# A change to a kernel

A Trainium2 kernel in Tile. Each change is traced through the code before it is run; then its result is given, and at the end why.

## The inputs

From the reference program:

~~~python
D_MODEL = 1024
BATCH = 1
SEQ = 512
DEPTH = 2
CHUNK = 64
Q_BLOCK = 128
N_HEADS = 4
HEAD_DIM = 128
BRANCH_W = N_HEADS * HEAD_DIM
RET_DK = HEAD_DIM
RET_DV = HEAD_DIM
GLA_DK = HEAD_DIM // 2
GLA_DV = HEAD_DIM
GLA_LOWRANK = 16
GLA_TAU = 16.0
FOX_D = HEAD_DIM
N_BRANCH = 3
D_FF = 2816
CONV_W = 3
ROPE_BASE = 10000.0
EPS = 1e-6
IN_SPLITS = (
    N_HEADS * RET_DK, N_HEADS * RET_DK, N_HEADS * RET_DV, N_HEADS * RET_DV,
    N_HEADS * GLA_DK, N_HEADS * GLA_DK, N_HEADS * GLA_DV, GLA_LOWRANK, N_HEADS * GLA_DV,
    N_HEADS * FOX_D, N_HEADS * FOX_D, N_HEADS * FOX_D, N_HEADS,
)
IN_W = sum(IN_SPLITS)
kernel_name = 'hybrid_ret_gla_fox_adaln_convffn'
F32 = jnp.float32
_drawn_inputs = setup_inputs
def setup_inputs(seed: int = 0) -> dict:
    key = jax.random.key(seed)
    ks = jax.random.split(key, 24)
    def nrm(k, shape, scale):
        return jax.random.normal(k, shape, F32) * scale
    L, D = DEPTH, D_MODEL
    return {
        'x': nrm(ks[0], (BATCH, SEQ, D), 1.0),
        'c': nrm(ks[1], (BATCH, D), 1.0),
        'norm1_g': 1.0 + nrm(ks[2], (L, D), 0.02),
        'norm2_g': 1.0 + nrm(ks[3], (L, D), 0.02),
        'w_ada': nrm(ks[4], (L, D, 6 * D), 0.5 * D ** -0.5),
        'b_ada': nrm(ks[5], (L, 6 * D), 0.02),
        'w_in': nrm(ks[6], (L, D, IN_W), D ** -0.5),
        'w_gla_a2': nrm(ks[7], (L, GLA_LOWRANK, N_HEADS * GLA_DK), GLA_LOWRANK ** -0.5),
        'b_gla_a': nrm(ks[8], (L, N_HEADS * GLA_DK), 0.1),
        'b_fox_f': 1.0 + nrm(ks[9], (L, N_HEADS), 0.1),
        'ret_norm_g': 1.0 + nrm(ks[10], (L, N_HEADS * RET_DV), 0.02),
        'gla_norm_g': 1.0 + nrm(ks[11], (L, GLA_DV), 0.02),
        'q_norm_g': 1.0 + nrm(ks[12], (L, FOX_D), 0.02),
        'k_norm_g': 1.0 + nrm(ks[13], (L, FOX_D), 0.02),
        'w_br': nrm(ks[14], (L, N_BRANCH, BRANCH_W, D), BRANCH_W ** -0.5),
        'w_mg': nrm(ks[15], (L, D, N_BRANCH * D), D ** -0.5),
        'b_mg': nrm(ks[16], (L, N_BRANCH * D), 0.02),
        'w_o': nrm(ks[17], (L, D, D), D ** -0.5),
        'w_up': nrm(ks[18], (L, D, 2 * D_FF), D ** -0.5),
        'w_conv': nrm(ks[19], (L, CONV_W, D_FF), CONV_W ** -0.5),
        'b_conv': nrm(ks[20], (L, D_FF), 0.02),
        'w_down': nrm(ks[21], (L, D_FF, D), D_FF ** -0.5),
    }
def setup_inputs(seed=0):
    import zlib
    import numpy as np
    out = dict(_drawn_inputs(seed))
    spreads = {}
    factors = {'norm1_g': 5.813,
     'norm2_g': 6.748,
     'b_gla_a': 7.698,
     'b_fox_f': 8.0,
     'ret_norm_g': 8.0,
     'gla_norm_g': 8.0,
     'q_norm_g': 8.0,
     'k_norm_g': 8.0,
     'b_mg': 8.0,
     'b_conv': 8.0}
    for name, (base, spread) in spreads.items():
        noise = np.random.default_rng([zlib.crc32(name.encode()), seed]).standard_normal(out[name].shape)
        drawn = base * np.exp(spread * noise) if base else spread * noise
        out[name] = jnp.asarray(drawn.astype(out[name].dtype))
    for name, factor in factors.items():
        out[name] = (out[name] * factor).astype(out[name].dtype)
    return out
~~~

## The kernel

This version passes the check below.

~~~python
from contextlib import ExitStack
import concourse.bass as bass
import concourse.tile as tile
from concourse import mybir
from concourse._compat import with_exitstack
F32 = mybir.dt.float32
F32R = mybir.dt.float32r
BF16 = mybir.dt.bfloat16
AF = mybir.ActivationFunctionType
ALU = mybir.AluOpType
AX = mybir.AxisListType
E_ = ("e", 0)
P0 = ("p", 0)
P1 = ("p", 1)
P2 = ("p", 2)
L = 2
GB0 = 8
NA = 3
D = 1024
S = 512
NH = 4
HD = 128
DFF = 2816
KD = D // 128
KFF = DFF // 128
NB = S // 128
EPS = 1e-6
GKW = 276
UW = 1024
PC = {}
_o = 0
for _n, _w in (("g1", 8), ("g2", 8), ("bada", 48), ("bmg", 24), ("cw0", 22), ("cw1", 22), ("cw2", 22),
               ("cb", 22), ("retg", 4), ("glag", 1), ("qg", 1), ("kg", 1), ("foxb", 1)):
    PC[_n] = (_o, _w)
    _o += _w
NP = _o
CC = {}
_o = 0
for _n, _w in (("ident", 128), ("suf", 128), ("mask", 128), ("ind", 2),
               ("eps", 1), ("heps", 1), ("one", 1), ("mhalf", 1)):
    CC[_n] = (_o, _w)
    _o += _w
NC = _o
@with_exitstack
def tile_hybrid_layers(ctx: ExitStack, tc: tile.TileContext, xT, cvec, wall, wada, par, a2, cst, tabs, out):
    nc = tc.nc
    PS = bass.MemoryType.PSUM
    const = ctx.enter_context(tc.tile_pool(name="const", bufs=1))
    slots = ctx.enter_context(tc.tile_pool(name="slots", bufs=NSLOT))
    wr_p = ctx.enter_context(tc.tile_pool(name="wr", bufs=4))
    wh_p = ctx.enter_context(tc.tile_pool(name="wh", bufs=4))
    wl_p = ctx.enter_context(tc.tile_pool(name="wl", bufs=4))
    sm_p = ctx.enter_context(tc.tile_pool(name="sm", bufs=2))
    psm = ctx.enter_context(tc.tile_pool(name="psm", bufs=8 - NA, space=PS))
    psa = ctx.enter_context(tc.tile_pool(name="psa", bufs=NA, space=PS))
    V, A, G, T, Q = nc.vector, nc.scalar, nc.gpsimd, nc.tensor, nc.sync
    def slot(nm, dt=F32):
        return slots.tile([128, S], dt, tag="slot", name=nm)
    def bm(nm="bm"):
        return psm.tile([128, S], F32, tag="m", name=nm)
    live = [0]
    def free(n=1):
        live[0] -= n
    def ba(nm="ba"):
        live[0] += 1
        return psa.tile([128, S], F32, tag="a", name=nm)
    C = const.tile([128, NC], F32, tag="cst", name="cst")
    def cc(n):
        o, w = CC[n]
        return C[:, o:o + w]
    P_l = [const.tile([128, NP], F32, tag=f"par{l}", name=f"par{l}") for l in range(L)]
    def pp(l, n, i=0, w=1):
        o, _ = PC[n]
        return P_l[l][:, o + i:o + i + w]
    mod = [const.tile([128, 48], F32, tag=f"mod{l}", name=f"mod{l}") for l in range(L)]
    der = [const.tile([128, 32], F32, tag=f"der{l}", name=f"der{l}") for l in range(L)]
    a2t = [const.tile([21, 256], F32, tag=f"a2{l}", name=f"a2{l}") for l in range(L)]
    cact = const.tile([128, D], F32, tag="cact", name="cact")
    crow = const.tile([1, D], F32, tag="crow", name="crow")
    ones = const.tile([128, 128], F32, tag="ones", name="ones")
    warm = const.tile([128, S], BF16, tag="warm", name="warm")
    x = [const.tile([128, S], F32, tag=f"x{k}", name=f"x{k}") for k in range(KD)]
    state = {"prep": 0, "dma": 0}
    raw, wgt = {}, {}
    NU = wall.shape[0]
    def dma_to(u):
        while state["dma"] < min(u, NU):
            i = state["dma"]
            raw[i] = wr_p.tile([128, UW], F32, tag="wr", name="wr")
            Q.dma_start(out=raw[i], in_=wall[i])
            state["dma"] += 1
    def prep_to(u):
        while state["prep"] < min(u, NU):
            i = state["prep"]
            dma_to(i + 1)
            hi = wh_p.tile([128, UW], F32R, tag="wh", name="wh")
            lo = wl_p.tile([128, UW], F32R, tag="wl", name="wl")
            r = raw.pop(i)
            A.copy(hi, r)
            V.tensor_tensor(lo, r, hi.bitcast(F32), op=ALU.subtract)
            wgt[i] = (hi, lo)
            state["prep"] += 1
    ada0 = {}
    ada_jobs = []
    ada_raw = []
    def ada_dma():
        if ada_jobs and not ada_raw:
            l, b, post = ada_jobs.pop(0)
            r = wr_p.tile([128, D], F32, tag="wr", name="ar")
            Q.dma_start(out=r, in_=wada[l * 48 + b])
            ada_raw.append((l, b, post, r))
    def ada_sum(l, b, r):
        V.scalar_tensor_tensor(out=r, in0=r, scalar=1.0, in1=cact, op0=ALU.mult, op1=ALU.mult,
                               accum_out=mod[l][:, b:b + 1])
    def ada_step():
        if ada_raw:
            l, b, post, r = ada_raw.pop(0)
            ada_sum(l, b, r)
            if post:
                post()
        ada_dma()
    def ada_need(l, sec):
        while any(j[:2] <= (l, sec * 8 + 7) for j in ada_raw + ada_jobs):
            ada_step()
    def ada_fin(l, sec, k0, k1):
        m = mod[l][:, sec * 8 + k0:sec * 8 + k1]
        b = pp(l, "bada", sec * 8 + k0, k1 - k0)
        if sec in (1, 4):
            V.scalar_tensor_tensor(out=m, in0=m, scalar=1.0, in1=b, op0=ALU.add, op1=ALU.add)
            V.tensor_tensor(m, m, pp(l, "g1" if sec == 1 else "g2", k0, k1 - k0), op=ALU.mult)
        else:
            V.tensor_tensor(m, m, b, op=ALU.add)
    for l in range(L):
        for sec in ((0, 1, 2, 3, 4, 5) if l else (2, 3, 4, 5)):
            for b in range(8):
                ada_jobs.append((l, sec * 8 + b, (lambda l=l, sec=sec: ada_fin(l, sec, 0, 8)) if b == 7 else None))
    def setup_layer(l):
        Q.dma_start(out=P_l[l], in_=par[l])
        Q.dma_start(out=a2t[l], in_=a2[l])
    def derive(l):
        d = der[l]
        V.tensor_scalar(d[:, 0:24], pp(l, "bmg", 0, 24), 0.5, None, op0=ALU.mult)
        V.tensor_scalar(d[:, 24:28], pp(l, "retg", 0, 4), 0.5, None, op0=ALU.mult)
        V.tensor_scalar(d[:, 28:29], pp(l, "glag"), 0.5, None, op0=ALU.mult)
        V.tensor_scalar(d[:, 29:30], pp(l, "qg"), float(HD) ** -0.5, None, op0=ALU.mult)
    pend = []
    active = []
    queue = []
    def flush():
        while pend:
            pend.pop(0)()
    def advance(kind):
        for g in list(active):
            t = g[1]
            if g[2] or t[0] != kind:
                continue
            if kind == "p" and live[0] + t[1] > NA:
                return
            if len(t) > 2 and not all(t[2]()):
                return
            g[2] = True
            g[1] = next(g[0], None)
            if g[1] is None:
                active.remove(g)
    def tick(n=1, fl=True):
        if fl:
            flush()
        for g in active:
            g[2] = False
        for _ in range(n):
            if queue and len(active) < 8 and tickcount[0] % rate[0] == 0:
                it = queue.pop(0)
                active.append([it, next(it), False])
        advance("e")
        advance("p")
        if ada_on[0] and tickcount[0] % 3 == 2:
            ada_step()
        tickcount[0] += 1
    tickcount = [0]
    rate = [1]
    ada_on = [True]
    def drain():
        flush()
        while active or queue:
            tick(1)
    def mm3(o, wh, wl, ah, al, first, last):
        T.matmul(o, lhsT=wh, rhs=ah, start=first, stop=False)
        T.matmul(o, lhsT=wh, rhs=al, start=False, stop=False)
        T.matmul(o, lhsT=wl, rhs=ah, start=False, stop=last)
    LA = 3
    cur = [0]
    hfree = {}
    def unit():
        u = cur[0]
        prep_to(u + 1)
        dma_to(u + LA)
        cur[0] += 1
        return wgt.pop(u)
    def ahead():
        prep_to(cur[0] + 2)
        dma_to(cur[0] + LA + 1)
    def col_block(act, evac, half=True, ticks=1):
        ahead()
        wh, wl = unit()
        o = bm()
        for kc in range(KD):
            sl = slice(kc * 128, kc * 128 + 128)
            mm3(o, wh[:, sl], wl[:, sl], act[kc][0], act[kc][1], kc == 0, kc == KD - 1)
            if kc == 3:
                tick(ticks)
        pend.append(lambda: evac(o))
        tick(ticks, False)
    HS = (slice(0, S // 2), slice(S // 2, S))
    FULL = slice(0, S)
    def square_acc(k, acc, ts=FULL):
        if k == 0:
            A.activation(acc[:, ts], x[k][:, ts], AF.Square)
        else:
            t = slot("sq")
            A.activation(t[:, ts], x[k][:, ts], AF.Square)
            V.tensor_tensor(acc[:, ts], acc[:, ts], t[:, ts], op=ALU.add)
    class Norm:
        def __init__(self, acc):
            self.acc = acc
            self.ps = bm("nrm")
            self.pb = bm("nrmb")
            self.rb = slot("rb")
            self.v = sm_p.tile([128, 4], F32, tag="v", name="v")
            self.r = sm_p.tile([128, 4], F32, tag="r", name="r")
        def sums(self, b0, b1):
            for b in range(b0, b1):
                T.matmul(self.ps[:, b:b + 1], lhsT=self.acc[:, b * 128:b * 128 + 128], rhs=ones[:, 0:1],
                         start=True, stop=True)
            v, r = self.v[:, b0:b1], self.r[:, b0:b1]
            V.tensor_scalar(v, self.ps[:, b0:b1], 1.0 / D, EPS, op0=ALU.mult, op1=ALU.add)
            G.tensor_tensor(r, v, cc("mhalf").to_broadcast([128, b1 - b0]), op=ALU.pow)
        def spread(self, b0, b1):
            for b in range(b0, b1):
                T.matmul(self.pb[:, b * 128:b * 128 + 128], lhsT=self.r[:, b:b + 1].to_broadcast([128, 128]),
                         rhs=cc("ident"), start=True, stop=True)
            ts = slice(b0 * 128, b1 * 128)
            A.copy(self.rb[:, ts], self.pb[:, ts])
    def h_alloc():
        return [(slot("hhi", F32R), slot("hlo", F32R)) for _ in range(KD)]
    def h_a(l, sec, k, rb, h, ts):
        Acol = mod[l][:, (sec + 1) * 8 + k:(sec + 1) * 8 + k + 1]
        Bcol = mod[l][:, sec * 8 + k:sec * 8 + k + 1]
        t = slot("ht")
        V.scalar_tensor_tensor(out=t[:, ts], in0=x[k][:, ts], scalar=Acol, in1=rb[:, ts], op0=ALU.mult, op1=ALU.mult)
        A.activation(h[k][0][:, ts], t[:, ts], AF.Identity, bias=Bcol)
        return t
    def h_b(l, sec, k, t, h, ts):
        Bcol = mod[l][:, sec * 8 + k:sec * 8 + k + 1]
        V.scalar_tensor_tensor(out=h[k][1][:, ts], in0=t[:, ts], scalar=Bcol, in1=h[k][0][:, ts].bitcast(F32),
                               op0=ALU.add, op1=ALU.subtract)
    def ada0_sums(kc):
        for i in range(2):
            part = sm_p.tile([128, 2], F32, tag="part", bufs=4, name="part")
            for q in range(2):
                r = ada0[kc, i, q]
                V.scalar_tensor_tensor(out=r, in0=r, scalar=1.0, in1=cact[:, q * S:q * S + S], op0=ALU.mult,
                                       op1=ALU.mult, accum_out=part[:, q:q + 1])
            m = mod[0][:, i * 8 + kc:i * 8 + kc + 1]
            G.tensor_tensor(m, part[:, 0:1], part[:, 1:2], op=ALU.add)
            G.tensor_tensor(m, m, pp(0, "bada", i * 8 + kc), op=ALU.add)
            if i:
                G.tensor_scalar(m, m, 1.0, None, op0=ALU.add)
                G.tensor_tensor(m, m, pp(0, "g1", kc), op=ALU.mult)
    def head_group(l, sec, nm, h, half):
        live[0] += NA
        GB = GB0 if not half else 6
        banks = [bm() for _ in range(GB - NA)] + [psa.tile([128, S], F32, tag="a", name="ga") for _ in range(NA)]
        got = {}
        def mms(kc, hf):
            ts = FULL if hf is None else HS[hf]
            for b in range(GB):
                f = kc * GB + b
                if f // 8 not in got:
                    ahead()
                    got[f // 8] = unit()
                wh, wl = got[f // 8]
                sl = slice((f % 8) * 128, (f % 8) * 128 + 128)
                o = banks[b][:, ts]
                st = kc == 0 and hf != 1
                sp = kc == KD - 1
                kw = {} if hf is None else {"skip_group_check": True}
                T.matmul(o, lhsT=wh[:, sl], rhs=h[kc][0][:, ts], start=st, stop=False, **kw)
                T.matmul(o, lhsT=wh[:, sl], rhs=h[kc][1][:, ts], start=False, stop=False, **kw)
                T.matmul(o, lhsT=wl[:, sl], rhs=h[kc][0][:, ts], start=False, stop=sp, **kw)
        if not half:
            ada0_sums(0)
            t = h_a(l, sec, 0, nm.rb, h, FULL)
            prep_to(1)
            ada0_sums(1)
            h_b(l, sec, 0, t, h, FULL)
            for kc in range(KD):
                if kc + 1 < KD:
                    t = h_a(l, sec, kc + 1, nm.rb, h, FULL)
                    if kc + 2 < KD:
                        ada0_sums(kc + 2)
                    h_b(l, sec, kc + 1, t, h, FULL)
                mms(kc, None)
        else:
            hq = [(1, 0), (2, 0), (3, 0), (0, 1), (1, 1)]
            for kc in range(2, KD):
                hq += [(kc + 2, 0)] * (kc + 2 < KD) + [(kc, 1)]
            hp = []
            def hc(n=1):
                for _ in range(n):
                    if hq:
                        kc, hf = hq.pop(0)
                        hp.append((kc, hf, h_a(l, sec, kc, nm.rb, h, HS[hf])))
                    if hp and (len(hp) > 1 or not hq):
                        kc, hf, t = hp.pop(0)
                        h_b(l, sec, kc, t, h, HS[hf])
            hc(2)
            mms(0, 0)
            nm.sums(2, 4)
            hc()
            mms(1, 0)
            nm.spread(2, 4)
            hc(2)
            mms(2, 0)
            for kc in range(KD):
                hc()
                mms(kc, 1)
                hc()
                if kc + 3 < KD:
                    mms(kc + 3, 0)
        return banks
    def tail_blocks(js, n, wof, act, upd, sq, acc, nxt):
        flush()
        os = {j: bm() for j in js}
        todo = {0: [], 1: []}
        for hf in (0, 1):
            for j in js:
                for kc in range(n):
                    def f(hf=hf, j=j, kc=kc):
                        wh, wl = wof(j, kc)
                        mm3(os[j][:, HS[hf]], wh, wl, act[kc][0][:, HS[hf]], act[kc][1][:, HS[hf]], kc == 0, kc == n - 1)
                        if kc == n - 1:
                            upd(j, os[j], HS[hf])
                            sq(j, acc, HS[hf])
                    todo[hf].append(f)
        for f in todo[0]:
            f()
        t = todo[1]
        for f in t[:7]:
            f()
        nm = Norm(acc)
        nm.sums(0, 2)
        for f in t[7:12]:
            f()
        nm.spread(0, 2)
        nxt(nm)
        for f in t[12:]:
            f()
        return nm
    def split(src, nm, scale=None):
        hi = slot(nm + "h", F32R)
        lo = slot(nm + "l", F32R)
        if scale is None:
            A.copy(hi, src)
            V.tensor_tensor(lo, src, hi.bitcast(F32), op=ALU.subtract)
        else:
            A.activation(hi, src, AF.Copy, scale=scale)
            V.scalar_tensor_tensor(out=lo, in0=src, scalar=scale, in1=hi.bitcast(F32), op0=ALU.mult, op1=ALU.subtract)
        return hi, lo
    def layer(l, nm, h):
        R = {}
        def qk_norm(i):
            raw_t = R["qk", i]
            sq = slot("qsq")
            yield E_
            A.activation(sq, raw_t, AF.Square)
            yield P1
            ps = ba("qn")
            T.matmul(ps, lhsT=ones, rhs=sq, start=True, stop=True)
            yield E_
            y, t, v = slot("qy"), sq, slot("qv")
            A.activation(y, ps, AF.Ln, bias=cc("eps"), scale=1.0 / HD)
            A.activation(v, ps, AF.Identity, bias=cc("heps"), scale=-0.5 / HD)
            A.activation(y, y, AF.Exp, scale=-0.5)
            V.tensor_tensor(t, y, y, op=ALU.mult)
            V.tensor_tensor(t, t, v, op=ALU.mult)
            free()
            V.scalar_tensor_tensor(out=y, in0=t, scalar=1.5, in1=y, op0=ALU.add, op1=ALU.mult)
            g = der[l][:, 29:30] if i < 4 else pp(l, "kg")
            V.scalar_tensor_tensor(out=raw_t, in0=raw_t, scalar=g, in1=y, op0=ALU.mult, op1=ALU.mult)
            R["qn", i] = True
        banks = head_group(l, 0, nm, h, l > 0)
        if l == 0:
            setup_layer(1)
            derive(1)
        def qk_evac(i):
            def f(o):
                R["qk", i] = slot("qk")
                if i % 2:
                    A.copy(R["qk", i], o)
                else:
                    V.tensor_copy(R["qk", i], o)
                queue.append(qk_norm(i))
            return f
        ahead()
        A.preload_act_table_set("natural_log_exp_and_others")
        for i, o in enumerate(banks):
            qk_evac(i)(o)
        free(NA)
        def tok_group(nunits, kper, width, evac):
            flush()
            os = [bm() for _ in range(NB)]
            k = 0
            for _ in range(nunits):
                ahead()
                wh, wl = unit()
                for kk in range(min(kper, KD - k)):
                    ws = slice(kk * width, kk * width + width)
                    for b in range(NB):
                        bs = slice(b * 128, b * 128 + 128)
                        o = os[b][:, 0:width]
                        T.matmul(o, lhsT=h[k][0][:, bs], rhs=wh[:, ws], start=k == 0, stop=False)
                        T.matmul(o, lhsT=h[k][0][:, bs], rhs=wl[:, ws], start=False, stop=False)
                        T.matmul(o, lhsT=h[k][1][:, bs], rhs=wh[:, ws], start=False, stop=k == KD - 1)
                    k += 1
                    if kk == 0:
                        tick()
                tick(1, False)
            for b in range(NB):
                pend.append(lambda b=b: evac(b, os[b]))
        def v_evac(nm):
            def f(b, o):
                R[nm, b] = slot(nm)
                if b % 2:
                    A.copy(R[nm, b], o)
                else:
                    V.tensor_copy(R[nm, b], o)
            return f
        def gk_evac(b, o):
            if b == 0:
                R["gk"] = [slot("gk"), slot("gk")]
                R["sml"] = sm_p.tile([128, NB, 20], F32, tag="sml", name="sml")
            A.copy(R["gk"][b // 2][:, (b % 2) * 256:(b % 2) * 256 + 256], o[:, 0:256])
            V.tensor_copy(R["sml"][:, b, :], o[:, 256:276])
            if b == NB - 1:
                queue.append(gates_item())
                queue.append(la_item(0))
                queue.append(la_item(1))
                for hh in range(NH):
                    for ib in range(NB):
                        queue.append(fox_item(hh, ib))
        def gates_item():
            yield P1
            ps = ba("smT")
            for b in range(NB):
                T.transpose(ps[0:20, b * 128:b * 128 + 128], in_=R["sml"][:, b, :], identity=cc("ident"))
            yield E_
            gl = slot("glrT")
            R["glrT"] = gl
            V.memset(gl[0:32, :], 1.0)
            V.tensor_copy(gl[0:20, :], ps[0:20, :])
            free()
            e = slot("fe")
            m = slot("fm")
            fb = pp(l, "foxb")[0:4]
            A.activation(e[0:4], gl[0:4], AF.Abs, bias=fb)
            A.activation(e[0:4], e[0:4], AF.Exp, scale=-1.0)
            A.activation(e[0:4], e[0:4], AF.Ln, bias=cc("one")[0:4])
            V.tensor_scalar(m[0:4], gl[0:4], fb, 0.0, op0=ALU.add, op1=ALU.min)
            yield E_
            V.tensor_tensor(m[0:4], m[0:4], e[0:4], op=ALU.subtract)
            V.memset(e[0:4], 1.0)
            cum = slot("cum")
            V.tensor_tensor_scan(cum[0:4], e[0:4], m[0:4], 0.0, op0=ALU.mult, op1=ALU.add)
            yield P1
            pc = ba("cumc")
            for b in range(NB):
                T.transpose(pc[:, b * 4:b * 4 + 4], in_=cum[0:4, b * 128:b * 128 + 128],
                            identity=cc("ident")[0:4, 0:4])
            cb = [slot("cumb") for _ in range(NH)]
            for hh in range(NH):
                Q.dma_start(out=cb[hh], in_=cum[hh:hh + 1, None, :].to_broadcast([1, 128, S]))
            yield E_
            R["cumc"] = sm_p.tile([128, 16], F32, tag="cumc", name="cumc")
            V.tensor_copy(R["cumc"], pc[:, 0:16])
            free()
            R["cumb"] = cb
        R["la"] = [None, None]
        R["kd"] = [None, None]
        R["an"] = [None, None]
        def la_item(bp):
            yield ("p", 1, lambda: ["glrT" in R])
            ps = ba("la")
            for j in range(2):
                b = 2 * bp + j
                T.matmul(ps[:, j * 256:j * 256 + 256], lhsT=R["glrT"][0:21, b * 128:b * 128 + 128], rhs=a2t[l],
                         start=True, stop=True)
            yield E_
            e, la = slot("lae"), slot("la")
            A.activation(e, ps, AF.Abs)
            A.activation(e, e, AF.Exp, scale=-1.0)
            A.activation(e, e, AF.Ln, bias=cc("one"))
            V.tensor_scalar(la, ps, 0.0, None, op0=ALU.min)
            free()
            yield E_
            V.tensor_tensor(la, la, e, op=ALU.subtract)
            yield P2
            pS, pa = ba("laS"), ba("lan")
            for j in range(2):
                T.matmul(pS[:, j * 256:j * 256 + 256], lhsT=cc("suf"), rhs=la[:, j * 256:j * 256 + 256],
                         start=True, stop=True)
            for p in range(2):
                for j in range(2):
                    o = p * 4 + j * 2
                    T.matmul(pa[:, o:o + 2], lhsT=la[:, j * 256 + p * 128:j * 256 + p * 128 + 128], rhs=cc("ind"),
                             start=True, stop=True)
            yield E_
            A.activation(e, pS, AF.Exp, scale=1.0 / 16.0)
            an = sm_p.tile([128, 8], F32, tag=f"an{bp}", name="an")
            A.activation(an, pa[:, 0:8], AF.Exp, scale=1.0 / 16.0)
            R["an"][bp] = an
            free(2)
            yield E_
            V.tensor_tensor(e, e, R["gk"][bp], op=ALU.mult)
            R["kd"][bp] = e
        def fox_item(hh, ib):
            w = (ib + 1) * 128
            qn, kn = R["qk", hh], R["qk", 4 + hh]
            yield ("p", 1, lambda: [("qn", hh) in R, ("qn", 4 + hh) in R, "cumb" in R])
            ps = ba("fs")
            T.matmul(ps[:, 0:w], lhsT=qn[:, ib * 128:w], rhs=kn[:, 0:w], start=True, stop=True)
            yield E_
            lt = slot("fl")
            st = sm_p.tile([128, 3], F32, tag="fst", bufs=6, name="fst")
            V.scalar_tensor_tensor(out=lt[:, 0:w], in0=ps[:, 0:w], scalar=R["cumc"][:, ib * 4 + hh:ib * 4 + hh + 1],
                                   in1=R["cumb"][hh][:, 0:w], op0=ALU.add, op1=ALU.subtract)
            V.tensor_tensor(lt[:, w - 128:w], lt[:, w - 128:w], cc("mask"), op=ALU.add)
            V.tensor_reduce(st[:, 0:1], lt[:, 0:w], axis=AX.X, op=ALU.max, negate=True)
            free()
            A.activation(lt[:, 0:w], lt[:, 0:w], AF.Exp, bias=st[:, 0:1], accum_out=st[:, 1:2])
            yield E_
            V.reciprocal(st[:, 2:3], st[:, 1:2])
            V.tensor_scalar(lt[:, 0:w], lt[:, 0:w], st[:, 2:3], None, op0=ALU.mult)
            yield P1
            pt = ba("fT")
            for j in range(ib + 1):
                T.transpose(pt[:, j * 128:j * 128 + 128], in_=lt[:, j * 128:j * 128 + 128], identity=cc("ident"))
            yield E_
            pT = slot("fpT")
            A.copy(pT[:, 0:w], pt[:, 0:w])
            free()
            yield P0 if ib else P1
            if ib == 0:
                R["fo", hh] = ba("fo")
            po = R["fo", hh]
            for j in range(ib + 1):
                T.matmul(po[:, ib * 128:ib * 128 + 128], lhsT=R["fv", j][:, hh * 128:hh * 128 + 128],
                         rhs=pT[:, j * 128:j * 128 + 128], start=j == 0, stop=j == ib)
            if ib < NB - 1:
                return
            yield E_
            R["br", 2, hh] = split(po, "fb")
            free()
        def rot_evac(nm, i):
            def f(o):
                r = slot(nm)
                t = slot("rt")
                V.tensor_tensor(t[0:64], o[64:128], R["sin"][0:64], op=ALU.mult)
                V.tensor_tensor(t[64:128], o[0:64], R["sin"][64:128], op=ALU.mult)
                V.tensor_tensor(r, o, R["cos"], op=ALU.mult)
                V.tensor_tensor(r, r, t, op=ALU.add)
                R[nm, i] = r
            return f
        def gate_evac(nm, i):
            def f(o):
                g = slot(nm)
                A.activation(g, o, AF.Tanh, scale=0.5)
                V.scalar_tensor_tensor(out=g, in0=g, scalar=1.0, in1=o, op0=ALU.add, op1=ALU.mult)
                R[nm, i] = g
            return f
        def gq_evac(i):
            def f(o):
                R["gq", i] = slot("gq")
                A.activation(R["gq", i], o, AF.Copy, scale=0.125)
            return f
        R["st"] = {}
        def kv_item(p, half):
            yield ("p", 2, lambda: [R["kd"][half] is not None, ("gv", NB - 1) in R])
            pk = [ba("kv"), ba("kv")]
            for c in range(4):
                n = half * 4 + c
                b, p0 = n // 2, (n % 2) * 64
                for e in range(2):
                    co = (b % 2) * 256 + p * 128 + e * 64
                    T.matmul(pk[c % 2][e * 64:e * 64 + 64, c * 128:c * 128 + 128],
                             lhsT=R["kd"][half][p0:p0 + 64, co:co + 64],
                             rhs=R["gv", b][p0:p0 + 64, (2 * p + e) * 128:(2 * p + e) * 128 + 128],
                             start=True, stop=True)
            yield E_
            st = slot("st")
            R["st"][p, half] = st
            for c in range(4):
                n = half * 4 + c
                o = st[:, c * 128:c * 128 + 128]
                if n == 0:
                    V.tensor_copy(o, pk[0][:, 0:128])
                else:
                    pv = st[:, (c - 1) * 128:c * 128] if c else R["st"][p, half - 1][:, 384:512]
                    j = p * 4 + c
                    V.scalar_tensor_tensor(out=o, in0=pv, scalar=R["an"][half][:, j:j + 1],
                                           in1=pk[c % 2][:, c * 128:c * 128 + 128], op0=ALU.mult, op1=ALU.add)
            free(2)
            R["std", p, half] = True
        def head_out(br, hh, os, rs, mean, gain, gate):
            for b in range(NB):
                o = os[:, b * 128:b * 128 + 128]
                if mean is None:
                    V.tensor_scalar(o, o, rs[:, b:b + 1], None, op0=ALU.mult)
                else:
                    V.tensor_scalar(o, o, mean[:, b:b + 1], rs[:, b:b + 1], op0=ALU.add, op1=ALU.mult)
            yield P1
            pt = ba("oT")
            for b in range(NB):
                T.transpose(pt[:, b * 128:b * 128 + 128], in_=os[:, b * 128:b * 128 + 128], identity=cc("ident"))
            yield E_
            V.scalar_tensor_tensor(out=os, in0=pt, scalar=gain, in1=gate, op0=ALU.mult, op1=ALU.mult)
            free()
            yield E_
            R["br", br, hh] = split(os, "ob")
        def gla_item(hh):
            p, e = hh // 2, hh % 2
            yield ("p", 1, lambda: [("std", p, 1) in R, ("gq", p) in R])
            po = ba("go")
            for n in range(8):
                r0 = (n % 2) * 64
                T.matmul(po[r0:r0 + 64, (n // 2) * 128:(n // 2) * 128 + 128],
                         lhsT=R["gq", p][e * 64:e * 64 + 64, n * 64:n * 64 + 64],
                         rhs=R["st"][p, n // 4][e * 64:e * 64 + 64, (n % 4) * 128:(n % 4) * 128 + 128],
                         start=True, stop=True)
            yield E_
            os, dump = slot("gos"), slot("gsq")
            st = sm_p.tile([128, 8], F32, tag="gst", bufs=4, name="gst")
            for b in range(NB):
                A.activation(dump[:, b * 128:b * 128 + 128], po[:, b * 128:b * 128 + 128], AF.Square,
                             accum_out=st[:, b:b + 1])
            V.tensor_copy(os, po)
            free()
            yield E_
            V.tensor_scalar(st[:, 0:4], st[:, 0:4], 1.0 / HD, EPS, op0=ALU.mult, op1=ALU.add)
            G.tensor_tensor(st[:, 4:8], st[:, 0:4], cc("mhalf").to_broadcast([128, 4]), op=ALU.pow)
            yield ("e", 0, lambda: [("gg", hh) in R])
            yield from head_out(1, hh, os, st[:, 4:8], None, der[l][:, 28:29], R["gg", hh])
        def ret_item(hh, jb):
            w = S - jb * 128
            yield ("p", 1, lambda: [("rq", hh) in R, ("rk", hh) in R, ("rv", NB - 1) in R, ("dec", hh) in R])
            ps = ba("rs")
            T.matmul(ps[:, 0:w], lhsT=R["rk", hh][:, jb * 128:jb * 128 + 128], rhs=R["rq", hh][:, jb * 128:S],
                     start=True, stop=True)
            yield E_
            pt = slot("rP")
            V.tensor_tensor(pt[:, 0:w], ps[:, 0:w], R["dec", hh][:, 0:w], op=ALU.mult)
            R["rP", hh, jb] = pt
            free()
            yield P0 if jb else P1
            if jb == 0:
                R["ro", hh] = ba("ro")
            po = R["ro", hh]
            for j in range(jb + 1):
                T.matmul(po[:, jb * 128:jb * 128 + 128],
                         lhsT=R["rP", hh, j][:, (jb - j) * 128:(jb - j) * 128 + 128],
                         rhs=R["rv", j][:, hh * 128:hh * 128 + 128], start=j == 0, stop=j == jb)
            if jb < NB - 1:
                return
            yield E_
            os, dump = slot("ros"), slot("rsq")
            st = sm_p.tile([128, 12], F32, tag="rst", bufs=4, name="rst")
            for b in range(NB):
                A.activation(os[:, b * 128:b * 128 + 128], po[:, b * 128:b * 128 + 128], AF.Identity,
                             accum_out=st[:, b:b + 1])
            free()
            yield E_
            V.tensor_scalar(st[:, 0:4], st[:, 0:4], -1.0 / HD, None, op0=ALU.mult)
            for b in range(NB):
                A.activation(dump[:, b * 128:b * 128 + 128], os[:, b * 128:b * 128 + 128], AF.Square,
                             bias=st[:, b:b + 1], accum_out=st[:, 4 + b:5 + b])
            yield E_
            V.tensor_scalar(st[:, 4:8], st[:, 4:8], 1.0 / HD, EPS, op0=ALU.mult, op1=ALU.add)
            G.tensor_tensor(st[:, 8:12], st[:, 4:8], cc("mhalf").to_broadcast([128, 4]), op=ALU.pow)
            yield ("e", 0, lambda: [("rg", hh) in R])
            yield from head_out(0, hh, os, st[:, 8:12], st[:, 0:4], der[l][:, 24 + hh:25 + hh], R["rg", hh])
        for i in range(len(banks), 8):
            col_block(h, qk_evac(i))
        tok_group(4, 2, 512, v_evac("fv"))
        tok_group(3, 3, GKW, gk_evac)
        R["cos"], R["sin"] = slot("cos"), slot("sin")
        Q.dma_start(out=R["cos"], in_=tabs[0])
        Q.dma_start(out=R["sin"], in_=tabs[1])
        for i in range(2):
            col_block(h, gq_evac(i))
        tok_group(4, 2, 512, v_evac("gv"))
        for i in range(4):
            col_block(h, rot_evac("rq", i))
        for p in range(2):
            for half in range(2):
                queue.append(kv_item(p, half))
        for i in range(4):
            col_block(h, rot_evac("rk", i))
        for i in range(4):
            col_block(h, gate_evac("gg", i))
        for hh in range(NH):
            queue.append(gla_item(hh))
        tok_group(4, 2, 512, v_evac("rv"))
        for hh in range(NH):
            R["dec", hh] = slot("dec")
            Q.dma_start(out=R["dec", hh], in_=tabs[2 + hh])
        for i in range(4):
            col_block(h, gate_evac("rg", i))
        for hh in range(NH):
            for jb in range(NB):
                queue.append(ret_item(hh, jb))
        mixed = [None] * KD
        ma = [None] * KD
        order = (2, 1, 0)
        for bi, br in enumerate(order):
            if bi == 2:
                for _ in range(200):
                    if not (queue or active):
                        break
                    tick()
            while ("br", br, NH - 1) not in R:
                tick()
            for pr in range(KD // 2):
                gts = {}
                def sg_evac(i, j, gts=gts):
                    def f(o):
                        g = slot("mg")
                        A.activation(g, o, AF.Tanh, scale=0.5, bias=der[l][:, i * 8 + j:i * 8 + j + 1])
                        gts[j] = g
                    return f
                for j in (2 * pr, 2 * pr + 1):
                    col_block(h, sg_evac(br, j))
                ahead()
                wh, wl = unit()
                for jj in range(2):
                    j = 2 * pr + jj
                    o = bm()
                    for kc in range(NH):
                        sl = slice((jj * 4 + kc) * 128, (jj * 4 + kc) * 128 + 128)
                        bh, bl = R["br", br, kc]
                        mm3(o, wh[:, sl], wl[:, sl], bh, bl, kc == 0, kc == NH - 1)
                    def y_evac(o=o, j=j, bi=bi, gts=gts):
                        if bi == 0:
                            mixed[j] = slot("mix")
                            V.scalar_tensor_tensor(out=mixed[j], in0=gts[j], scalar=1.0, in1=o, op0=ALU.add,
                                                   op1=ALU.mult)
                        else:
                            g = gts[j]
                            V.scalar_tensor_tensor(out=g, in0=g, scalar=1.0, in1=o, op0=ALU.add, op1=ALU.mult)
                            V.tensor_tensor(mixed[j], mixed[j], g, op=ALU.add)
                            if bi == 2:
                                ma[j] = split(mixed[j], "mx", 0.5)
                    if jj:
                        tick(1, False)
                    pend.append(y_evac)
        flush()
        drain()
        h.clear()
        def updater(sec):
            def f(j, o, ts=FULL):
                V.scalar_tensor_tensor(out=x[j][:, ts], in0=o[:, ts], scalar=mod[l][:, sec * 8 + j:sec * 8 + j + 1],
                                       in1=x[j][:, ts], op0=ALU.mult, op1=ALU.add)
            return f
        upd = updater(2)
        ada_need(l, 2)
        acc2 = slot("acc")
        NT = 2
        for j in range(KD - NT):
            def up_evac(o, j=j):
                upd(j, o)
                square_acc(j, acc2)
            col_block(ma, up_evac)
        tw = {}
        for j in range(KD - NT, KD):
            ahead()
            tw[j] = unit()
        ada_need(l, 3)
        ada_need(l, 4)
        h2 = h_alloc()
        def first_h(sec, ll, hh):
            return lambda nm: h_b(ll, sec, 0, h_a(ll, sec, 0, nm.rb, hh, HS[0]), hh, HS[0])
        nm2 = tail_blocks(range(KD - NT, KD), KD,
                          lambda j, kc: (tw[j][0][:, kc * 128:kc * 128 + 128], tw[j][1][:, kc * 128:kc * 128 + 128]),
                          ma, upd, square_acc, acc2, first_h(3, l, h2))
        act = [None] * KFF
        def ff_evac(j, pu, pg):
            t = slot("fu")
            A.activation(t, pu, AF.Identity, bias=pp(l, "cb", j), scale=pp(l, "cw2", j))
            V.scalar_tensor_tensor(out=t[:, 1:S], in0=pu[:, 0:S - 1], scalar=pp(l, "cw1", j), in1=t[:, 1:S],
                                   op0=ALU.mult, op1=ALU.add)
            V.scalar_tensor_tensor(out=t[:, 2:S], in0=pu[:, 0:S - 2], scalar=pp(l, "cw0", j), in1=t[:, 2:S],
                                   op0=ALU.mult, op1=ALU.add)
            A.activation(t, t, AF.Silu)
            V.tensor_tensor(t, t, pg, op=ALU.mult)
            act[j] = split(t, "fa")
        fb = head_group(l, 3, nm2, h2, True)
        ahead()
        for j in range(3):
            pend.append(lambda j=j: ff_evac(j, fb[2 * j], fb[2 * j + 1]))
        free(NA)
        for j in range(3, KFF):
            hold = {}
            def pu_evac(o, hold=hold):
                hold["u"] = o
            def pg_evac(o, hold=hold, j=j):
                ff_evac(j, hold["u"], o)
            col_block(h2, pu_evac)
            col_block(h2, pg_evac)
        flush()
        h2.clear()
        upd5 = updater(5)
        ada_need(l, 5)
        last = l == L - 1
        acc3 = None if last else slot("acc")
        got = {}
        def wd(j, kc):
            f = j * KFF + kc
            if f // 8 not in got:
                ahead()
                got[f // 8] = unit()
            sl = slice((f % 8) * 128, (f % 8) * 128 + 128)
            return got[f // 8][0][:, sl], got[f // 8][1][:, sl]
        def store(j, ts=FULL):
            Q.dma_start(out=out[j * 128:j * 128 + 128, ts], in_=x[j][:, ts])
        for j in range(KD if last else KD - 1):
            o = bm()
            for kc in range(KFF):
                wh, wl = wd(j, kc)
                mm3(o, wh, wl, act[kc][0], act[kc][1], kc == 0, kc == KFF - 1)
                if kc % 4 == 3:
                    tick()
            def dn_evac(o=o, j=j):
                upd5(j, o)
                if last:
                    store(j)
                else:
                    square_acc(j, acc3)
            pend.append(dn_evac)
        flush()
        if last:
            return None, None
        ada_need(l + 1, 0)
        ada_need(l + 1, 1)
        hn = h_alloc()
        return tail_blocks([KD - 1], KFF, wd, act, upd5, square_acc, acc3, first_h(0, l + 1, hn)), hn
    with tc.manual_schedule():
        V.memset(warm, 0.0)
        V.memset(ones, 1.0)
        Q.dma_start(out=crow, in_=cvec)
        for k in range(KD):
            Q.dma_start(out=x[k], in_=xT[k * 128:k * 128 + 128, :])
        setup_layer(0)
        Q.dma_start(out=C, in_=cst)
        h = h_alloc()
        for k in range(KD):
            for i in range(2):
                for q in range(2):
                    ada0[k, i, q] = slot("ad")
                    Q.dma_start(out=ada0[k, i, q], in_=wada[i * 8 + k, :, q * S:q * S + S])
            dma_to(k + 1 if k < 3 else 4)
        wps = bm("warm")
        def heat(n):
            for _ in range(n):
                T.matmul(wps, lhsT=warm[:, 0:128], rhs=warm, start=True, stop=True)
        pc = [bm("cb"), bm("cb")]
        for i in range(2):
            T.matmul(pc[i], lhsT=ones[0:1, :], rhs=crow[0:1, i * S:i * S + S], start=True, stop=True)
        heat(12)
        acc = slot("acc")
        for k in range(KD):
            if k in (0, 2):
                A.activation(cact[:, k // 2 * S:k // 2 * S + S], pc[k // 2], AF.Silu)
            square_acc(k, acc)
        nm = Norm(acc)
        nm.sums(0, 4)
        heat(3)
        nm.spread(0, 4)
        heat(5)
        derive(0)
        for l in range(L):
            nm, h = layer(l, nm, h)
NSLOT = 63
def _layout(inputs):
    import numpy as np
    f = {k: np.asarray(v) for k, v in inputs.items()}
    w_in = f["w_in"]
    offs = {}
    o = 0
    for n, w in (("rq", 512), ("rk", 512), ("rv", 512), ("rg", 512), ("gq", 256), ("gk", 256), ("gv", 512),
                 ("glr", 16), ("gg", 512), ("fq", 512), ("fk", 512), ("fv", 512), ("ff", 4)):
        offs[n] = (o, o + w)
        o += w
    def blk(w, j):
        m = w[:, j * 128:(j + 1) * 128]
        return m.reshape(-1, 128, 128)
    units = []
    def put(tiles):
        units.append(np.concatenate(list(tiles), axis=1))
    for l in range(L):
        sec = {n: w_in[l][:, a:b] for n, (a, b) in offs.items()}
        qk = np.concatenate([sec["fq"], sec["fk"]], axis=1)
        gb = 6 if l else GB0
        flat = [blk(qk, b)[k] for k in range(KD) for b in range(gb)]
        for i in range(0, len(flat), 8):
            put(flat[i:i + 8])
        for b in range(gb, 8):
            put(blk(qk, b))
        def tok(w, kper):
            wd = w.shape[1]
            for k0 in range(0, KD, kper):
                t = [w[k * 128:(k + 1) * 128] for k in range(k0, min(k0 + kper, KD))]
                n = sum(a.shape[1] for a in t)
                if n < UW:
                    t.append(np.zeros((128, UW - n), np.float32))
                put(t)
        def cols(w):
            for j in range(w.shape[1] // 128):
                put(blk(w, j))
        tok(sec["fv"], 2)
        tok(np.concatenate([sec["gk"], sec["ff"], sec["glr"]], axis=1), 3)
        cols(sec["gq"])
        tok(sec["gv"], 2)
        cols(sec["rq"])
        cols(sec["rk"])
        cols(sec["gg"])
        tok(sec["rv"], 2)
        cols(sec["rg"])
        for br in (2, 1, 0):
            wg = f["w_mg"][l][:, br * D:(br + 1) * D]
            wb = f["w_br"][l, br]
            for pr in range(KD // 2):
                put(blk(wg, 2 * pr))
                put(blk(wg, 2 * pr + 1))
                put(list(blk(wb, 2 * pr)) + list(blk(wb, 2 * pr + 1)))
        cols(f["w_o"][l])
        wu = f["w_up"][l][:, :DFF]
        wg = f["w_up"][l][:, DFF:]
        grp = [blk(w, j) for j in range(3) for w in (wu, wg)]
        flat = [grp[b][k] for k in range(KD) for b in range(6)]
        for i in range(0, 48, 8):
            put(flat[i:i + 8])
        for j in range(3, KFF):
            put(blk(wu, j))
            put(blk(wg, j))
        tiles = [t for j in range(KD) for t in blk(f["w_down"][l], j)]
        for i in range(0, len(tiles), 8):
            put(tiles[i:i + 8])
    wall = np.stack(units)
    wada = np.ascontiguousarray(f["w_ada"].transpose(0, 2, 1)).reshape(L * 48, 128, D)
    par = np.zeros((L, 128, NP), np.float32)
    def pcol(l, n, v):
        a, w = PC[n]
        par[l, :, a:a + w] = v.reshape(w, 128).T
    for l in range(L):
        pcol(l, "g1", f["norm1_g"][l])
        pcol(l, "g2", f["norm2_g"][l])
        pcol(l, "bada", f["b_ada"][l])
        pcol(l, "bmg", f["b_mg"][l])
        for i in range(3):
            pcol(l, f"cw{i}", f["w_conv"][l, i])
        pcol(l, "cb", f["b_conv"][l])
        pcol(l, "retg", f["ret_norm_g"][l])
        pcol(l, "glag", f["gla_norm_g"][l])
        pcol(l, "qg", f["q_norm_g"][l])
        pcol(l, "kg", f["k_norm_g"][l])
        par[l, 0:4, PC["foxb"][0]] = f["b_fox_f"][l]
    a2 = np.zeros((L, 21, 256), np.float32)
    a2[:, 4:20] = f["w_gla_a2"]
    a2[:, 20] = f["b_gla_a"]
    cst = np.zeros((128, NC), np.float32)
    def cput(n, v):
        a, w = CC[n]
        cst[:, a:a + w] = v
    ar = np.arange(128)
    same = (ar[:, None] // 64) == (ar[None, :] // 64)
    cput("ident", np.eye(128))
    cput("suf", same & (ar[:, None] > ar[None, :]))
    cput("mask", np.where(ar[:, None] >= ar[None, :], 0.0, -1e30))
    cput("ind", (ar[:, None] // 64) == np.arange(2)[None, :])
    cput("eps", EPS)
    cput("heps", -0.5 * EPS)
    cput("one", 1.0)
    cput("mhalf", -0.5)
    half = HD // 2
    inv = np.float32(10000.0) ** (-np.arange(half, dtype=np.float32) / np.float32(half))
    ang = (np.arange(S, dtype=np.float32)[:, None] * inv[None, :]).T
    cos, sin = np.cos(ang), np.sin(ang)
    tabs = np.zeros((6, 128, S), np.float32)
    tabs[0] = np.concatenate([cos, cos])
    tabs[1] = np.concatenate([-sin, sin])
    lg = np.log1p(-np.exp2(-5.0 - np.arange(4, dtype=np.float64)))
    j = np.arange(128)[:, None]
    i = np.arange(S)[None, :]
    later = i // 64 > j // 64
    intra = i // 64 == j // 64
    for hh in range(NH):
        dec = np.where(intra, np.exp(np.abs(i - j) * lg[hh]), np.where(later, np.exp((i - j) * lg[hh]), 0.0))
        tabs[2 + hh] = dec * float(HD) ** -0.5
    return {
        "xT": np.ascontiguousarray(f["x"][0].T), "cvec": np.ascontiguousarray(f["c"]), "wall": wall, "wada": wada,
        "par": par, "a2": a2, "cst": cst, "tabs": tabs,
    }
def kernel(**inputs):
    import numpy as _np
    import concourse.bacc as _bacc
    import concourse.tile as _tile
    from concourse import mybir as _mybir
    from concourse.bass_utils import run_bass_kernel_spmd as _run
    arrays = _layout(inputs)
    nc = _bacc.Bacc("TRN2", target_bir_lowering=False, num_devices=1)
    args = [nc.dram_tensor(n, a.shape, _mybir.dt.from_np(a.dtype), kind="ExternalInput").ap() for n, a in arrays.items()]
    out = nc.dram_tensor("out", (D, S), _mybir.dt.float32, kind="ExternalOutput").ap()
    with _tile.TileContext(nc) as tc:
        tile_hybrid_layers(tc, *args, out)
    r = _run(nc, [arrays], core_ids=[0])
    return _np.ascontiguousarray(r.results[0]["out"].T)[None]
~~~

## The check

Each version is built for the chip and then run in the instruction-level simulator with its race detector on. The run must end, and the outputs must be finite and agree with the reference within bounds. A version can fail by a data race, a semaphore race, a deadlock, NaN or inf, wrong values, a read of memory that it has not written, or a refusal by the build. The simulator fills memory that was never written with NaN and refuses most reads of bytes that still belong to an earlier tile. Tile gives a tile its slot at its first write; tiles of one tag take their slots in the order in which the code first writes them, while other ready work may be reordered; a deadlock over slots is found when the kernel is built. The race detector takes semaphore waits and drains, with what follows from them, as order. Queue order serves between TensorE's matmuls and transposes, except in the row-tile case below; on another engine it does not order a compute instruction's write after an earlier compute instruction's read, whatever the distance. It also counts as data races, when nothing orders them, two engines on one PSUM bank and 32-partition quadrant, reads included; two matmuls from different row tiles of one tiling mode into one bank and quadrant; and two Pool instructions in which different Q7 cores both read or both write the same 16 partitions, the cores being counted from each operand's start partition. A wait on an engine's compute instruction covers its earlier compute instructions. Most reads of SBUF or PSUM bytes last written under another tensor's name are refused, padding included.

## Change 1, to the kernel above

~~~diff
--- before.py
+++ after.py
@@ -173,7 +173,7 @@
                 active.append([it, next(it), False])
         advance("e")
         advance("p")
-        if ada_on[0] and tickcount[0] % 3 == 2:
+        if ada_on[0] and tickcount[0] % 2 == 1:
             ada_step()
         tickcount[0] += 1
     tickcount = [0]
@@ -187,18 +187,16 @@
         T.matmul(o, lhsT=wh, rhs=ah, start=first, stop=False)
         T.matmul(o, lhsT=wh, rhs=al, start=False, stop=False)
         T.matmul(o, lhsT=wl, rhs=ah, start=False, stop=last)
-    LA = 3
     cur = [0]
-    hfree = {}
+    depth = [3]
+    def ahead():
+        prep_to(cur[0] + depth[0])
+        dma_to(cur[0] + depth[0] + 2)
     def unit():
         u = cur[0]
         prep_to(u + 1)
-        dma_to(u + LA)
         cur[0] += 1
         return wgt.pop(u)
-    def ahead():
-        prep_to(cur[0] + 2)
-        dma_to(cur[0] + LA + 1)
     def col_block(act, evac, half=True, ticks=1):
         ahead()
         wh, wl = unit()
@@ -269,6 +267,7 @@
     def head_group(l, sec, nm, h, half):
         live[0] += NA
         GB = GB0 if not half else 6
+        depth[0] = 2
         banks = [bm() for _ in range(GB - NA)] + [psa.tile([128, S], F32, tag="a", name="ga") for _ in range(NA)]
         got = {}
         def mms(kc, hf):
@@ -327,6 +326,7 @@
                 hc()
                 if kc + 3 < KD:
                     mms(kc + 3, 0)
+        depth[0] = 3
         return banks
     def tail_blocks(js, n, wof, act, upd, sq, acc, nxt):
         flush()
@@ -389,6 +389,7 @@
             V.scalar_tensor_tensor(out=raw_t, in0=raw_t, scalar=g, in1=y, op0=ALU.mult, op1=ALU.mult)
             R["qn", i] = True
         banks = head_group(l, 0, nm, h, l > 0)
+        ada_on[0] = False
         if l == 0:
             setup_layer(1)
             derive(1)
@@ -539,7 +540,7 @@
             A.activation(lt[:, 0:w], lt[:, 0:w], AF.Exp, bias=st[:, 0:1], accum_out=st[:, 1:2])
             yield E_
             V.reciprocal(st[:, 2:3], st[:, 1:2])
-            V.tensor_scalar(lt[:, 0:w], lt[:, 0:w], st[:, 2:3], None, op0=ALU.mult)
+            A.activation(lt[:, 0:w], lt[:, 0:w], AF.Copy, scale=st[:, 2:3])
             yield P1
             pt = ba("fT")
             for j in range(ib + 1):
@@ -567,7 +568,7 @@
                 V.tensor_tensor(t[0:64], o[64:128], R["sin"][0:64], op=ALU.mult)
                 V.tensor_tensor(t[64:128], o[0:64], R["sin"][64:128], op=ALU.mult)
                 V.tensor_tensor(r, o, R["cos"], op=ALU.mult)
-                V.tensor_tensor(r, r, t, op=ALU.add)
+                G.tensor_tensor(r, r, t, op=ALU.add)
                 R[nm, i] = r
             return f
         def gate_evac(nm, i):
@@ -717,6 +718,7 @@
         for hh in range(NH):
             for jb in range(NB):
                 queue.append(ret_item(hh, jb))
+        ada_on[0] = True
         mixed = [None] * KD
         ma = [None] * KD
         order = (2, 1, 0)
@@ -779,6 +781,7 @@
                 square_acc(j, acc2)
             col_block(ma, up_evac)
         tw = {}
+        depth[0] = 2
         for j in range(KD - NT, KD):
             ahead()
             tw[j] = unit()
@@ -850,6 +853,7 @@
         ada_need(l + 1, 0)
         ada_need(l + 1, 1)
         hn = h_alloc()
+        depth[0] = 2
         return tail_blocks([KD - 1], KFF, wd, act, upd5, square_acc, acc3, first_h(0, l + 1, hn)), hn
     with tc.manual_schedule():
         V.memset(warm, 0.0)
~~~

### Trace

1. The hunks, in diff order.
 - `tick`: the `ada_step` period goes from every third tick to every second. Touches tag "wr" and `mod`.
 - `LA` and `hfree` go; `depth=[3]` comes in; `ahead` becomes `prep_to(cur+depth)`, `dma_to(cur+depth+2)`; `unit` loses its `dma_to`. Tags "wr", "wh", "wl", 4 slots each.
 - `head_group`: depth 2 at entry, 3 at exit.
 - `layer`: `ada_on` False after the first head group, True after the `ret_item` queueing.
 - `fox_item`: the normalisation moves from `V.tensor_scalar` to `A.activation(... AF.Copy, scale=st[:, 2:3])`.
 - `rot_evac`: the last add moves from V to G.
 - depth 2 before the `tw` loop and before the closing `tail_blocks`.

2. Names. Is `LA` or `hfree` read elsewhere? `LA` occurred only in the replaced bodies and `hfree` nowhere. `depth` is a list bound before any call, and its writes are item stores, so no scoping fault arises. Closed.

3. `unit` without its `dma_to`. Can it reach a unit whose raw tile is not loaded? Every caller (`col_block`, `tok_group`, `mms`, the merge, `tw`, `wd`) calls `ahead()` just before, and `prep_to` calls `dma_to(i + 1)` itself. Closed.

4. First trips. Startup loads raws 0..3, filling the four "wr" slots. `prep_to(1)` splits unit 0. The first `mms` calls `ahead` with cur=0, depth 2: `prep_to(2)`, `dma_to(4)`. These equal the old numbers, since the old `ahead` was cur+2 and cur+3+1. At cur=7, units up to 8 are split and raws 9, 10 are outstanding. Then depth is 3 and the standalone `ahead()` has cur=8: it splits 9 and 10 and loads 11 and 12. The "wh" slots of 9 and 10 come from 5 and 6, whose matmuls are all written by then.

5. Steady state at depth 3. `ahead` at cur=u has u, u+1, u+2 split, so u+2 takes the slot of u-2. Is there a read of u-2 still to be written? `col_block` and the merge write all matmuls of a unit before the next `ahead`. `tok_group` uses each unit only inside its own loop trip. Deferred closures in `pend` read PSUM only. So u-2 is finished in program order, and the A copy waits only on earlier instructions. Four slots hold u-1..u+2. Closed.

6. `w_o` tail. Let the two `tw` units be c and c+1. The last depth-3 `col_block` has cur=c-1 and splits through c+1. With depth 2, cur=c splits nothing new; cur=c+1 splits c+2, in the slot of c-2. Both `tw` units are then read twice (both halves) in `tail_blocks`, with no `ahead` inside. Nothing takes their slots. In the following head group cur=c+2 splits c+3 (slot of c-1), then cur=c+3 splits c+4 (slot of c), after the tail's last matmul. Closed.

7. Half head group: six units, H0..H5, six tiles per kc. The second half of kc runs up to three kc behind.
 - `mms(2,0)` opens H2 and splits H3: H0..H3 occupy four slots.
 - `mms(4,0)` opens H3 and splits H4, in H0's slot. H0's last read is `mms(1,1)`, written just before.
 - `mms(5,0)` opens H4 and splits H5, in H1's slot; H1's last read is `mms(2,1)`, already written.
 - `mms(6,0)` opens H5 and splits the next unit in H2's slot, after `mms(3,1)`.
 Depth 3 here would want H4 at `mms(2,0)`, before H0's last reads; `depth[0] = 2` at entry prevents it.

8. Down projection. 176 tiles make units 0..21. For j=6, f=152 opens unit 19 at depth 3 and splits 20 and 21; 18 is finished after f=151. The last block uses f=154..175, units 19, 20, 21, each read for both halves. Depth is 2 by then: opening 20 splits up to 21 (no-op); opening 21 splits 22, in the slot of 18. Live: 19, 20, 21, 22, exactly four. Unit 23 comes in the next head group, after the second half. Closed. In the last layer depth stays 3 with ordinary use, and `min(u, NU)` bounds both loops.

9. The "wr" ring. At depth 3, after `ahead`, raws cur+3 and cur+4 are outstanding; at depth 2, cur+2 and cur+3. Either way two, with at most one ada tile, against four slots. Now that `ada_on` is False through attention, an ada tile can be held across dozens of units in layer 1. Does a held tile block the others? Slots come from a free pool, so three stay in circulation: at most two outstanding raws and the next one, whose predecessor has been split by earlier instructions. The passing code also held one ada tile across the whole FFN head group, which has no ticks, while more than four raws passed. That resolves the rotation question. Depth 2 to 3: the raws needed (H+7, H+8) are already loaded, two are split, two loaded. No overflow.

10. Ada results. Might layer 0's sections be late with the pause? `ada_need(l, 2)`, 3, 4, 5 and `(l + 1, 0)`, `(l + 1, 1)` step until no job at or below that section remains, including one in `ada_raw`. The posts run `ada_fin` before readers. `ada_step` takes nothing from "slot" or PSUM, so item order is unaffected. Closed.

11. The fox normalisation. `st[:, 2:3]` is written by `V.reciprocal` just before, and `lt` by the A exp; Tile orders both against the A read. The operands are fp32 in SBUF starting at partition 0. The Trainium skill's ScalarE page says scale may be a [128,1] pointer operand, and that copy is filler in every table set, so no wrong table is read. Is Copy legal with a tensor scale? The kernel uses Copy with an immediate scale and Identity with a pointer scale; a builder limit on bias would not apply, as none is given. A small residual doubt remains. Transposes on T read `lt` afterwards under the same name. Values match the old multiply.

12. The rotary add on G. `r` and `t` are "slot" tiles in SBUF; the PSUM input `o` stays with V, as the Trainium skill's GPSIMD page demands. `t` is fully written as two 64-partition halves and `r` whole. Does the Pool race arise? Every Pool operand here starts at partition 0 and spans 128, so each core meets only its own 16 partitions across Pool instructions. V writes before and T reads after are cross-engine dependencies that Tile tracks. `t` is reused only after G's read. Closed.

13. Weighing. No certain fault was found. The tightest place is the last down block, where units 19..22 fill all four "wh" slots; `depth[0] = 2` ahead of `tail_blocks([KD - 1], ...)` closes it. The riskiest new access is the Copy with pointer scale, which reads freshly reciprocated bytes and rests on a documented operand form. If anything failed, a build refusal there or a slot deadlock would come first; the forecast is a pass.

Verdict before the run: it passes the check (chance of passing: 91 in 100).

### Result

The version passed the check.

## Why change 1 passed

A near version deadlocked:

~~~text
DeadlockException: Deadlock detected!
Tile wh_7105 (needed by I-7107, InstTensorCopy from kernel.py::99) is waiting for a slot of tag 'wh' (without tag= or offset=, a tile's tag is its name) of pool 'wh' (bufs=4); all of that tag's slots are held by wh_6964, wh_6994, wh_7024, wh_7075.
Tile wr_7315 (needed by I-7316, InstDMACopy from kernel.py::90) is waiting for a slot of tag 'wr' (without tag= or offset=, a tile's tag is its name) of pool 'wr' (bufs=4); all of that tag's slots are held by wr_7028, wr_7079, wr_7109, wr_7274.
If the tiles on a line above must be live at the same time, raise bufs= for their tag or give some of them another tag.
[cut]
~~~

From that version to this one:

~~~diff
--- before.py
+++ after.py
@@ -782,4 +782,5 @@
             col_block(ma, up_evac)
         tw = {}
+        depth[0] = 2
         for j in range(KD - NT, KD):
             ahead()
@@ -853,4 +854,5 @@
         ada_need(l + 1, 1)
         hn = h_alloc()
+        depth[0] = 2
         return tail_blocks([KD - 1], KFF, wd, act, upd5, square_acc, acc3, first_h(0, l + 1, hn)), hn
     with tc.manual_schedule():
~~~

The change could most easily have broken in layer 0's last down block. `tail_blocks([KD - 1], KFF, ...)` runs the first half of f = 154..175, then the second half, so units 19, 20 and 21 (counted within the down projection) stay needed until the second half has read them. Tag "wh" has four slots.

With `depth[0] = 2`, opening unit 20 splits nothing. Opening unit 21 splits 22, into the slot that 18 left. Unit 23 is split only in the next head group, after the second half.

The near version kept depth 3 there: opening 20 split 22, and opening 21 asked for 23 while 19 was still to be read. Its message fits by count. Splitting and loading make 6 ids and a unit's matmuls 24, the step of 30 from wh_6964 to 6994 to 7024. The step of 51 to wh_7075 adds 21: four for the update and square, sixteen from `h_alloc`, one from `bm`. So wh_7105 is likely unit 23, and the holders 19 to 22. The "wr" line likely follows, raw 23 (wr_7028) being unsplit.

The deciding rule, from the check's slot order and the message: a tile needs a slot at its first write, and where `tc.manual_schedule()` fixes each engine's order, that write deadlocks if every slot's holder has a last read still to be written that depends on work written behind it.

The trace in hindsight. The forecast was right. Step 8 decided it: "Live: 19, 20, 21, 22, exactly four", with 23 left to the next head group; the near version's message bears this out. Recounted, one clause of step 8 is false: opening 19 splits only 21, since opening 18 at depth 3 had already split 20; the count of live units stands. Step 5's "read PSUM only" is too strong, since the closures also read SBUF tiles (`y_evac` reads `gts`), though none of tags "wh" or "wl". Step 9's ada tile held through layer 1 does not arise: the steps of exactly 30 span ticks that would have run `ada_step`, so no ada job is left by the end of layer 0. Step 11's doubt about Copy with a pointer scale is settled for the build and the simulator; a chip run is not run. The `depth[0] = 2` line before the `tw` loop looks unneeded for slots: at depth 3, c+3 would take the slot of c-1, already read, and the head group would take c's slot only after the tail. That version is not run alone.

To carry over. When a prefetch depth over a ring of tiles is raised, count, at each loop that reads its units twice, the units still to be read plus those split ahead, and compare that with `bufs` at the last unit opened before the second pass.
